# A change to a kernel

A Trainium2 kernel in Tile for eight cores. Each change is traced through the code before it is run; then its result is given, and at the end why.

## The inputs

From the reference program:

~~~python
D_MODEL = 1024
BATCH = 1
SEQ = 1024
DEPTH = 1
CHUNK = 64
N_MEM = 256
EPS = 1e-6
ROPE_THETA = 10000.0
NEG = -1e30
A_HEADS = 4
A_DK = 64
A_DV = 2 * A_DK
A_QK_W = A_HEADS * 2 * A_DK
A_WIDTH = A_HEADS * A_DV
Q_BLOCK = 128
B_HEADS = 8
B_DH = 64
B_WIDTH = B_HEADS * B_DH
B_LEFT_CHUNKS = 8
B_MAX_REL = 256
X_HEADS = 4
X_DH = D_MODEL // X_HEADS
D_FF = -(-(8 * D_MODEL) // (3 * 256)) * 256
OFF_QA = 0
OFF_KA = OFF_QA + A_QK_W
OFF_VA = OFF_KA + A_QK_W
OFF_QB = OFF_VA + A_WIDTH
OFF_KB = OFF_QB + B_WIDTH
OFF_VB = OFF_KB + B_WIDTH
OFF_GA = OFF_VB + B_WIDTH
OFF_GB = OFF_GA + D_MODEL
IN_COLS = OFF_GB + D_MODEL
kernel_name = "hybrid_diffattn_chunkband_memxattn_swiglu"
_drawn_inputs = setup_float32
def setup_float32(seed: int = 0) -> dict:
    key = jax.random.key(0)
    ks = jax.random.split(key, 24)
    nrm = lambda k, shape, sc: jax.random.normal(k, shape, jnp.float32) * sc
    gain = lambda k, shape: 1.0 + 0.05 * jax.random.normal(k, shape, jnp.float32)
    L = DEPTH
    return {
        "x": nrm(ks[0], (BATCH, SEQ, D_MODEL), 1.0),
        "mem": nrm(ks[1], (BATCH, N_MEM, D_MODEL), 1.0),
        "norm_mix_g": gain(ks[2], (L, D_MODEL)),
        "w_in": nrm(ks[3], (L, D_MODEL, IN_COLS), D_MODEL ** -0.5),
        "lam_q1": nrm(ks[4], (L, A_DK), 0.1),
        "lam_k1": nrm(ks[5], (L, A_DK), 0.1),
        "lam_q2": nrm(ks[6], (L, A_DK), 0.1),
        "lam_k2": nrm(ks[7], (L, A_DK), 0.1),
        "subln_g": gain(ks[8], (L, A_DV)),
        "rel_bias": nrm(ks[9], (L, B_HEADS, 2 * B_MAX_REL + 1), 0.1),
        "w_up_a": nrm(ks[10], (L, A_WIDTH, D_MODEL), A_WIDTH ** -0.5),
        "w_up_b": nrm(ks[11], (L, B_WIDTH, D_MODEL), B_WIDTH ** -0.5),
        "w_out": nrm(ks[12], (L, D_MODEL, D_MODEL), D_MODEL ** -0.5),
        "norm_cross_g": gain(ks[13], (L, D_MODEL)),
        "norm_mem_g": gain(ks[14], (L, D_MODEL)),
        "w_cq": nrm(ks[15], (L, D_MODEL, D_MODEL), D_MODEL ** -0.5),
        "w_ckv": nrm(ks[16], (L, D_MODEL, 2 * D_MODEL), D_MODEL ** -0.5),
        "w_co": nrm(ks[17], (L, D_MODEL, D_MODEL), D_MODEL ** -0.5),
        "norm_ffn_g": gain(ks[18], (L, D_MODEL)),
        "w_gate_up": nrm(ks[19], (L, D_MODEL, 2 * D_FF), D_MODEL ** -0.5),
        "w_down": nrm(ks[20], (L, D_FF, D_MODEL), D_FF ** -0.5),
        "norm_final_g": gain(ks[21], (D_MODEL,)),
    }
def setup_float32(seed=0):
    import zlib
    import numpy as np
    out = dict(_drawn_inputs(seed))
    spreads = {}
    factors = {'lam_k1': 4.019,
     'lam_q2': 4.261,
     'rel_bias': 8.0,
     'norm_cross_g': 8.0,
     'norm_mem_g': 7.287,
     'norm_ffn_g': 8.0}
    for name, (base, spread) in spreads.items():
        noise = np.random.default_rng([zlib.crc32(name.encode()), seed]).standard_normal(out[name].shape)
        drawn = base * np.exp(spread * noise) if base else spread * noise
        out[name] = __import__('jax').numpy.asarray(drawn.astype(out[name].dtype))
    for name, factor in factors.items():
        out[name] = (out[name] * factor).astype(out[name].dtype)
    return out
def setup_inputs():
    return {k: jnp.asarray(v).astype(jnp.bfloat16) for k, v in setup_float32(0).items()}
~~~

## The kernel

This version passes the check below. Parts that the changes do not touch are left out, as marked.

~~~python
import numpy as np
import ml_dtypes
from concourse import mybir, bass
from concourse.libnrt import PhysicalAddress, logical_to_physical_core_id, get_dma_mask_from_physical
I32 = mybir.dt.int32
BF = mybir.dt.bfloat16
H = mybir.dt.float16
FR = mybir.dt.float32r
F32 = mybir.dt.float32
ACTF = mybir.ActivationFunctionType
ALU = mybir.AluOpType
AX = mybir.AxisListType
EPS = 1e-6
LAM_INIT = 0.8 - 0.6
def input_shard_spec():
    rows = (None, ("core_a", "core_b", "hbm"), None)
    return {"rel_bias": rows, "x": rows, "w_down": (None, None, "hbm"), "norm_final_g": ("hbm",)}
def _route(arm, src, dst):
    base = arm.logical - arm.logical % 8
    ps, pd = (logical_to_physical_core_id(base + r, 0) for r in (src, dst))
    pa = PhysicalAddress.from_phys(pd, node_id=arm.pa.node_id)
    return pa.rid, pa.pnc, get_dma_mask_from_physical(ps, pd)
# ... lines 23 to 28 left out
    lo = (np.arange(1024) % 128) < 64
# ... lines 30 to 40 left out
def kernel(tc, ins, outs):
    nc = tc.nc
    G8 = [list(range(8))]
# ... lines 44 to 49 left out
    def kp(w, n0=None, n1=None):
        a = w[0].rearrange("(k p) n -> p k n", p=128)
        return a if n0 is None else a[:, :, n0:n1]
    P = tc.tile_pool(name="P", bufs=1)
    pp = P.__enter__()
    PS = tc.tile_pool(name="PS", bufs=1, space=bass.MemoryType.PSUM)
    ps = PS.__enter__()
    def big():
        return ps.tile([128, 1024], F32, tag="big", bufs=3, name="big")
    def sm():
        return ps.tile([128, 512], F32, tag="sm", bufs=2, name="sm")
    def pst(dt):
        return ps.tile([128, 1024], dt, tag="sm", bufs=2, name="pst")
    def wtile(name, dt=BF):
        return pp.tile([128, 8, 1024], dt, tag="W", bufs=8, name=name)
# ... lines 65 to 70 left out
    CH = [(i * 512, min(512, 2816 - i * 512)) for i in range(6)]
    W_gu = {}
    Gr = pp.tile([128, 8, 256], H, name="Gr")
    yAr = pp.tile([128, 8, 128], H, name="yAr")
    yBr = pp.tile([128, 8, 64], H, name="yBr")
    KVr = pp.tile([128, 8, 512], H, name="KVr")
    cm = pp.tile([128, 256], BF, name="cm")
    ident, anti = cm[:, 0:128], cm[:, 128:256]
    id16 = pp.tile([128, 128], H, name="id16")
    id2 = pp.tile([128, 128], BF, name="id2")
    wz = pp.tile([128, 512], BF, name="wz")
    id2h = pp.tile([128, 128], H, name="id2h")
    zero = pp.tile([128, 128], H, name="zero")
    ones = pp.tile([128, 128], H, name="ones")
    onec = pp.tile([128, 1], BF, name="onec")
    gmx = pp.tile([8, 128], BF, name="gmx")
    grow = pp.tile([24, 128], BF, name="grow")
    gf = pp.tile([128, 4, 8], F32, name="gf")
    gb = pp.tile([128, 2, 8], BF, name="gb")
    xoT = pp.tile([128, 8, 128], BF, name="xoT")
    x1T = pp.tile([128, 8, 128], H, name="x1T")
    subg = pp.tile([128, 1], BF, name="subg")
    subf = pp.tile([128, 1], F32, name="subf")
    gfin = pp.tile([128, 512], BF, name="gfin")
    lamt = pp.tile([128, 4, 64], BF, name="lamt")
    lam = pp.tile([128, 8], F32, name="lam")
    EN = mybir.EngineType
    MS = tc.manual_schedule(engines={EN.PE, EN.Activation, EN.DVE, EN.SP, EN.Pool})
# ... lines 99 to 102 left out
    EP = tc.tile_pool(name="E", bufs=1)
    ep = EP.__enter__()
    tab = ep.tile([64, 2, 1024], H, name="tab")
    dgx = ep.tile([128, 128], H, name="dgx")
    x_own = ep.tile([128, 1024], BF, tag="xo", name="x_own")
    rs_own = ep.tile([128, 1], F32, name="rs_own")
    e1 = ep.tile([1, 384], BF, name="e1")
    e1h = ep.tile([1, 768], H, name="e1h")
    e1c = ep.tile([1, 1], F32, name="e1c")
    TB = ep.tile([128, 384], H, name="TB")
    QA = ep.tile([128, 1024], H, name="QA")
    KA = ep.tile([128, 1024], H, name="KA")
    QB = ep.tile([128, 1024], H, name="QB")
    KB = ep.tile([128, 1024], H, name="KB")
    NMA = ep.tile([128, 8, 65], H, name="NMA")
    NMB = ep.tile([128, 8], H, name="NMB")
    VV = ep.tile([128, 8, 193], H, name="VV")
    V_own = xall[:, 7, 512:1024].bitcast(H)
    yB_s = ep.tile([128, 8, 64], H, name="yB_s")
    mraw = xall[:, 0:2, :]
    mT = xall[:, 2:4, :].bitcast(H).rearrange("p a (b f) -> p (a b) f", f=256)
    DR = tc.tile_pool(name="DR", bufs=1, space=bass.MemoryType.DRAM)
    dr = DR.__enter__()
    extd = dr.tile([1, 768], H, name="extd")
    gated = dr.tile([8, 16], H, name="gated")
# ... lines 128 to 137 left out
    for i, off in enumerate([0, 1536, 512, 2048]):
        nc.sync.dma_start(out=Win[:, :, i * 64:(i + 1) * 64], in_=wi[:, :, bass.ds(pid * 64 + off, 64)])
    def load_w(W, n, ks=(0, 2, 4, 6)):
        for a in ks:
            b = a + (1 if len(ks) in (3, 5) else 2)
            nc.sync.dma_start(out=W[:, a:b, :], in_=kp(ins[n])[:, a:b, :])
    def load_gu(j, us=(0, 1), ks=(0, 4)):
        o, n = CH[j]
        if j not in W_gu:
            W_gu[j] = wtile(f"W_gu{j}").rearrange("p k (u n) -> p k u n", u=2)
        for u in us:
            for a in ks:
                b = a + (2 if ks == (0, 2) else 4)
                nc.sync.dma_start(out=W_gu[j][:, a:b, u, 0:n], in_=kp(ins["w_gate_up"], u * 2816 + o, u * 2816 + o + n)[:, a:b])
    gates = []
    def gate(ap):
        gates.append(1)
        nc.sync.dma_start(out=gated[len(gates):len(gates) + 1, :], in_=ap)
    epst = pp.tile([128, 2], F32, name="epst")
    ms0 = ep.tile([128, 8], F32, name="ms0")
    hs = ep.tile([128, 8, 128], H, tag="ys", name="hs")
# ... lines 159 to 164 left out
    def rsqrt_(y, m, eps, n=1):
        w = pool["s"].tile([128, 3, n], F32, tag="nw", bufs=3, name="nw")
# ... lines 167 to 170 left out
        for c in (3.0, 12.0):
# ... lines 172 to 177 left out
            nc.vector.scalar_tensor_tensor(dst, w[:, 2], c, w[:, 1], ALU.subtract, ALU.mult)
    def transp(src, dst, ev):
        p = pst(BF)
        for k in range(8):
            nc.tensor.transpose(p[:, k * 128:(k + 1) * 128], src[:, k * 128:(k + 1) * 128], ident)
        pr = p[:].rearrange("p (k f) -> p k f", k=8)
        if ev == "dve":
            nc.vector.tensor_copy(dst[:, :, :], pr)
        else:
            nc.scalar.copy(dst[:, :, :], pr)
    nc.scalar.activation(ms0[:, 7:8], epst[:, 1:2], ACTF.Sqrt)
    def v3(ap, k=4):
        return ap.rearrange("p (k f) -> p k f", k=k)
    def warm(n):
        p = big()
        for _ in range(n):
            nc.tensor.matmul(p[:, 0:512], wz[:, 0:128], wz[:], start=True, stop=True)
    KS = ((0, 2), (2, 5), (5, 8))
    def norm_T(src, dg, dst, gain, a, b):
        p = sm()
        for k in range(a, b):
            nc.tensor.matmul(p[:, (k - a) * 128:(k - a + 1) * 128], src[:, k * 128:k * 128 + 128], dg, start=True, stop=True)
        nc.vector.tensor_tensor(dst[:, a:b, :], v3(p[:, 0:(b - a) * 128], b - a), gain[:, a:b].unsqueeze(2).to_broadcast([128, b - a, 128]), ALU.mult)
# ... lines 201 to 213 left out
    for i, (a, b) in enumerate(KS):
        norm_T(x_own, dgx[:], hs, gf[:, 0], a, b)
        inc = cc.remote_dma_broadcast_einops(hT[:, :, a * 128:b * 128], hs[:, a:b, :].rearrange("p k f -> p (k f)"), remote_sem=cc.sems[4 + i], repeat="R p f -> S p R f")
        cc.wait_inc(cc.sems[4 + i], inc, acquire=[hT[:, :, a * 128:b * 128]])
    nc.vector.memset(QA[:], 0.0)
    nc.vector.memset(KA[:], 0.0)
# ... lines 220 to 226 left out
    for tile_, side, a, b, row in mask_rows:
# ... lines 228 to 246 left out
    nc.sync.dma_start(out=Win[:, :, 832:960], in_=wk[:, :, bass.ds(pid * 128 + 1024, 128)])
    for i, n in enumerate(["w_up_a", "w_up_b"]):
        for a in (0, 2):
            nc.sync.dma_start(out=W_ups[:, i * 4 + a:i * 4 + a + 2, :], in_=kp(ins[n])[:, a:a + 2, :])
    load_w(W_out, "w_out")
    load_w(W_cq, "w_cq")
    cosT, sinT = tab[:, 0], tab[:, 1]
    raw, pqk = {}, {}
    def proj(half, blk, ks):
        for k in ks:
            nc.tensor.matmul(pqk[half, blk], W_qk[:, k, blk * 128:(blk + 1) * 128], hv[:, half * 4:half * 4 + 4, k, :], start=(k == 0), stop=(k == 7))
    def rcopy(half, blk):
        raw[half, blk] = ep.tile([128, 512], H, tag="raw", bufs=3, name="raw")
        nc.scalar.copy(raw[half, blk][:], pqk[half, blk])
    def rope(half, blk):
        hs_ = slice(half * 512, half * 512 + 512)
        A, B = ((QA, QB), (KA, KB))[blk]
        p = raw[half, blk]
        r1 = ep.tile([64, 512], H, tag="r1", name="r1")
        r2 = ep.tile([64, 512], H, tag="r2", name="r2")
        nc.vector.tensor_tensor(r1[:], p[0:64, :], cosT[:, hs_], ALU.mult)
        nc.vector.tensor_tensor(r2[0:32, :], p[32:64, :], sinT[32:64, hs_], ALU.mult)
        nc.vector.tensor_tensor(r2[32:64, :], p[0:32, :], sinT[0:32, hs_], ALU.mult)
        nc.vector.tensor_tensor(A[0:64, hs_], r1[:], r2[:], ALU.add)
        nc.gpsimd.tensor_copy(B[64:128, hs_], p[64:128, :])
    blocks = [(0, 0), (0, 1), (1, 0), (1, 1)]
    warm(1)
    pgf = sm()
    nc.tensor.matmul(pgf[:, 0:24], grow[:], ident[0:24, 0:24], start=True, stop=True)
    nc.vector.tensor_copy(gf[:, 1:4].rearrange("p a k -> p (a k)"), pgf[:, 0:24])
    warm(1)
# ... lines 278 to 288 left out
    yA_s = ep.tile([128, 8, 128], H, tag="ys", name="yA_s")
    rsm = ep.tile([128, 2], F32, name="rsm")
    rsl = ep.tile([128, 2], F32, name="rsl")
    rsh = ep.tile([128, 2], H, name="rsh")
    rbm = ep.tile([128, 256], F32, name="rbm")
    dgm = ep.tile([128, 2, 2, 128], H, name="dgm")
    def mem_stats(t):
        nc.scalar.activation(xall[:, 5, :], mraw[:, t, :], ACTF.Square, scale=0.5, accum_out=ms0[:, t + 2:t + 3])
    def mem_rstd():
        nc.scalar.activation(rsl[:], ms0[:, 2:4], ACTF.Sqrt, scale=1.0 / 256, bias=epst[:, 0:1])
        nc.scalar.activation(ms0[:, 6:7], epst[:, 1:2], ACTF.Exp)
        nc.vector.reciprocal(rsm[:], rsl[:])
        nc.gpsimd.tensor_copy(rsh[:], rsm[:])
        nc.gpsimd.tensor_tensor(rsl[:], rsm[:], rsh[:], ALU.subtract)
        for t in range(2):
            nc.gpsimd.tensor_scalar(dgm[:, 0, t], id16[:], rsm[:, t:t + 1], None, ALU.mult)
            nc.gpsimd.tensor_scalar(dgm[:, 1, t], id16[:], rsl[:, t:t + 1], None, ALU.mult)
    nc.gpsimd.memset(zero[:], 0.0)
    nc.gpsimd.tensor_scalar(id2h[:], ident, 2.0, None, ALU.mult)
    nc.gpsimd.tensor_scalar(id2[:], ident, 2.0, None, ALU.mult)
    nc.gpsimd.tensor_scalar(gb[:, 0], gf[:, 2, :], 0.5, None, ALU.mult)
    nc.gpsimd.tensor_copy(gb[:, 1], gf[:, 3, :])
    PTA = [ep.tile([128, 1024 - 128 * kt], H, name=f"PTA{kt}") for kt in range(8)]
    def pieces(lo, hi, step=512):
        c = lo
        while c < hi:
            n = min(hi, (c // step + 1) * step)
            yield c, n
            c = n
    def max_A(t):
        w = (t + 1) * 128
        p = big()
        for a, b in pieces(0, w):
            nc.tensor.matmul(p[:, a:b], QA[:, t * 128:(t + 1) * 128], KA[:, a:b], start=True, stop=True)
        nc.vector.tensor_reduce(NMA[:, t, 64:65], p[:, 0:w], AX.X, ALU.max, negate=True)
    def max_B(t):
        k0 = max(0, t - 4)
        w = (t + 1 - k0) * 128
        p = big()
        for a, b in pieces(0, w):
            nc.tensor.matmul(p[:, a:b], QB[:, t * 128:(t + 1) * 128], KB[:, k0 * 128 + a:k0 * 128 + b], start=True, stop=False)
        for kt in range(max(0, t - 2), t + 1):
            d = t - kt
            o = (kt - k0) * 128
            nc.tensor.matmul(p[:, o:o + 128], TB[:, d * 128:(d + 1) * 128], anti, start=False, stop=(o + 128 == w or (o + 128) % 512 == 0))
        nc.vector.tensor_reduce(NMB[:, t:t + 1], p[:, 0:w], AX.X, ALU.max, negate=True)
    def v_proj(t):
        p = sm()
        for i in range(2):
            for k in range(8):
                nc.tensor.matmul(p[:, i * 128:i * 128 + 128], hv[:, t + i, k, :], W_vv[:, k, :], start=(k == 0), stop=(k == 7))
        pv_ = p[:, 0:256].rearrange("p (t f) -> p t f", t=2)
        nc.scalar.copy(v3(V_own, 8)[:, t:t + 2, :], pv_[:, :, 0:64])
        nc.scalar.copy(VV[:, t:t + 2, 129:193], pv_[:, :, 64:128])
    def v_swap():
        for arm in tc.SwitchCoreId([EN.Pool], n=128):
            me = arm.logical % 8
            rid, pnc, mask = _route(arm, me, me ^ 1)
            cc.remote_dma_fused([bass.RemoteDMATransfer(srcs=[bass.Src(V_own)], dsts=[bass.Dst(V_par, rid=rid, pnc=pnc, write_sem=cc.sems[7].sem)], dma_engine_mask=mask)])
        nc.gpsimd.tensor_copy(VV[:, :, 64:128], v3(V_own, 8))
    def v_take():
        cc.wait_inc(cc.sems[7], 16, acquire=[V_par])
        nc.gpsimd.tensor_copy(VV[:, :, 0:64], v3(V_par, 8))
    def aug_A(hq):
        p = sm()
        for i in range(4):
            t = hq * 4 + i
            nc.tensor.matmul(p[0:65, i * 128:(i + 1) * 128], NMA[:, t, :], ident, start=True, stop=True)
        nc.scalar.copy(QA[64:65, hq * 512:(hq + 1) * 512], p[64:65, :])
    def aug_B(hq):
        p = big() if hq else sm()
        for i in range(4):
            t = hq * 4 + i
            nc.tensor.matmul(p[0:1, i * 128:(i + 1) * 128], NMB[:, t:t + 1], ident, start=True, stop=True)
        nc.scalar.copy(QB[0:1, hq * 512:(hq + 1) * 512], p[0:1, 0:512])
    def mem_T(t, a):
        p = pst(BF)
        for k in range(4):
            c = (a * 4 + k) * 128
            nc.tensor.transpose(p[:, k * 128:(k + 1) * 128], mraw[:, t, c:c + 128], ident)
        nc.vector.tensor_tensor(mT[:, a * 4:a * 4 + 4, t * 128:(t + 1) * 128], v3(p[:, 0:512]), gf[:, 1, a * 4:a * 4 + 4].unsqueeze(2).to_broadcast([128, 4, 128]), ALU.mult)
    def mem_rb():
        p = sm()
        for i in range(2):
            nc.tensor.matmul(p[:, 0:256], ones[:], dgm[:, i], start=(i == 0), stop=(i == 1))
        nc.scalar.copy(rbm[:], p[:, 0:256])
    def mem_k():
        p = big()
        for k in range(8):
            nc.tensor.matmul(p[:, 0:256], W_kv[:, k, 0:128], mT[:, k, :], start=(k == 0), stop=(k == 7))
        return p
    def mem_v():
        p2 = big()
        for t in range(2):
            for k in range(8):
                nc.tensor.matmul(p2[:, t * 128:(t + 1) * 128], mT[:, k, t * 128:(t + 1) * 128], W_kv[:, k, 128:256], start=(k == 0), stop=(k == 7))
        return p2
    def mem_kv_ev(p, p2):
        KV_s = ep.tile([128, 512], H, tag="xo", name="KV_s")
        for t in range(2):
            nc.scalar.activation(KV_s[:, 256 + t * 128:384 + t * 128], p2[:, t * 128:(t + 1) * 128], ACTF.Copy, scale=rsm[:, t:t + 1])
        nc.vector.tensor_tensor(KV_s[:, 0:256], p[:, 0:256], rbm[:], ALU.mult)
        inc = cc.remote_dma_broadcast_einops(KVr[:], KV_s[:], remote_sem=cc.sems[3], repeat="R p f -> S p R f")
        cc.wait_inc(cc.sems[3], inc, acquire=[KVr[:]])
    v_proj(0)
    v_proj(2)
# ... lines 395 to 404 left out
    PTB = []
    def PTB_tiles():
        lo = ep.tile([128, 3, 640], H, name="PTB_lo")
        PTB.extend(lo[:, kt, :] for kt in range(3))
        PTB.extend(ep.tile([128, 128 * (min(kt + 4, 7) - kt + 1)], H, name=f"PTB{kt}") for kt in range(3, 8))
        G.append(ep.tile([128, 8, 256], H, name="G_s"))
    G = []
    def st_A(kt):
        w = 1024 - kt * 128
        p = big()
        for a, b in pieces(0, w):
            nc.tensor.matmul(p[:, a:b], KA[:, kt * 128:(kt + 1) * 128], QA[:, kt * 128 + a:kt * 128 + b], start=True, stop=True)
        nc.scalar.activation(PTA[kt][:, :], p[:, 0:w], ACTF.Exp, scale=0.125)
    def st_B(kt):
        w = 128 * (min(kt + 4, 7) - kt + 1)
        p = big()
        for a, b in pieces(0, w):
            nc.tensor.matmul(p[:, a:b], KB[:, kt * 128:(kt + 1) * 128], QB[:, kt * 128 + a:kt * 128 + b], start=True, stop=(a != 0))
        m = min(w, 384)
        nc.tensor.matmul(p[:, 0:m], anti, TB[:, 0:m], start=False, stop=True)
        nc.scalar.activation(PTB[kt][:, :], p[:, 0:w], ACTF.Exp, scale=0.125)
    def g_mm(ab, hh, p=None, ks=range(8)):
        p = p or sm()
        for k in ks:
            nc.tensor.matmul(p[:, 0:512], W_g[:, k, ab * 128:ab * 128 + 128], hv[:, hh * 4:hh * 4 + 4, k, :], start=(k == 0), stop=(k == 7))
        return p, ab, hh
    def g_ev(p, ab, hh):
        nc.scalar.activation(G[0][:, hh * 4:hh * 4 + 4, ab * 128:(ab + 1) * 128], v3(p[:, 0:512]), ACTF.Tanh, scale=0.5)
    rs = ep.tile([128, 16], F32, name="rs")
    def pv(ts, PT, y, lag, w, vo, lo):
        p = sm()
        v = p[:, 0:len(ts) * w].rearrange("p (t f) -> p t f", f=w)
        for i, t in enumerate(ts):
            k0 = max(0, t - lag)
            for kt in range(k0, t + 1):
                o = (t - kt) * 128
                nc.tensor.matmul(v[:, i, :], PT[kt][:, o:o + 128], VV[:, kt, vo:vo + w], start=(kt == k0), stop=(kt == t))
            yield
        n = len(ts)
        r = rs[:, ts[0] + (8 if lo else 0):ts[0] + n + (8 if lo else 0)]
        nc.vector.reciprocal(r, v[:, :, lo:lo + 1].rearrange("p t o -> p (t o)"))
        d = w - 1
        src = v[:, :, 0:d] if lo else v[:, :, 1:w]
        nc.vector.tensor_tensor(y[:, ts[0]:ts[0] + n, :], src, r.unsqueeze(2).to_broadcast([128, n, d]), ALU.mult)
        yield
    def pv_A(ts):
        return pv(ts, PTA, yA_s, 8, 129, 0, 128)
    def pv_B(ts):
        return pv(ts, PTB, yB_s, 4, 65, 128, 0)
    def run(g):
        for _ in g:
            pass
# ... lines 457 to 471 left out
    def lambda_(i):
        l2 = xall[:, 7, 0:256].bitcast(F32).rearrange("p (a f) -> p a f", a=2)
        if i == 0:
            nc.vector.tensor_tensor(l2[:, 0], lamt[:, 0], lamt[:, 1], ALU.mult)
            nc.vector.tensor_tensor(l2[:, 1], lamt[:, 2], lamt[:, 3], ALU.mult)
            nc.vector.tensor_reduce(lam[:, 0:2], l2, AX.X, ALU.add)
        elif i == 1:
            nc.scalar.activation(lam[:, 2:4], lam[:, 0:2], ACTF.Exp)
        else:
            nc.vector.tensor_tensor(lam[:, 4:5], lam[:, 3:4], lam[:, 2:3], ALU.subtract)
            nc.vector.tensor_scalar(lam[:, 5:6], lam[:, 4:5], -LAM_INIT, None, ALU.add)
            nc.vector.tensor_scalar(subf[:], subg[:], 1.0 - LAM_INIT, None, ALU.mult)
    for kt in range(8):
# ... lines 485 to 500 left out
        if kt == 5:
            g_ev(*g0)
            inc = cc.remote_dma_broadcast_einops(Gr[:], G[0][:], remote_sem=cc.sems[0], rearrange="R p S f -> S p R f")
            cc.wait_inc(cc.sems[0], inc, acquire=[Gr[:]])
            gate(G[0][0:1, 7, 240:256])
            load_w(W_co, "w_co", (0, 1, 2))
# ... lines 507 to 512 left out
    run(pv_A([6, 7]))
    inc = cc.remote_dma_broadcast_einops(yAr[:], yA_s[:], remote_sem=cc.sems[1], rearrange="R p S f -> S p R f")
    cc.wait_inc(cc.sems[1], inc, acquire=[yAr[:]])
    gate(yA_s[0:1, 7, 0:16])
    load_w(W_co, "w_co", (3, 4, 5, 6, 7))
# ... lines 518 to 528 left out
    wtmp = ep.tile([128, 12], F32, name="wtmp")
    yv = yAr[:].rearrange("p (h c) f -> p h c f", c=2)
    st_B(4)
    for a in (0, 64):
        nc.vector.scalar_tensor_tensor(o32[:, :, a:a + 64], yv[:, :, 1, a:a + 64], lam[:, 5:6], yv[:, :, 0, 64 - a:128 - a], ALU.mult, ALU.add)
    for h in range(4):
        nc.vector.scalar_tensor_tensor(osq[:, h], o32[:, h], 2.0, o32[:, h], ALU.mult, ALU.mult, accum_out=wtmp[:, 4 + h:5 + h])
    next(pb0)
    st_B(5)
# ... lines 538 to 543 left out
    pgn = big()
    nc.tensor.matmul(pgn[:, 0:512], ones[0:1, :], gfin[0:1, :], start=True, stop=True)
    next(pb1)
    rsqrt_(wtmp[:, 8:12], wtmp[:, 4:8], EPS, 4)
    for h in range(4):
        nc.vector.tensor_scalar(dgo[:, h], id16[:], wtmp[:, 8 + h:9 + h], None, ALU.mult)
    nc.scalar.copy(gfin[:], pgn[:, 0:512])
    run(pb0)
    run(pb1)
    inc = cc.remote_dma_broadcast_einops(yBr[:], yB_s[:], remote_sem=cc.sems[2], rearrange="R p S f -> S p R f")
    cc.wait_inc(cc.sems[2], inc, acquire=[yBr[:]])
    gate(yB_s[0:1, 7, 0:16])
    load_gu(0, (0,), (4,))
    load_gu(0, (1,))
    load_gu(1)
    def up_mm(s_, p, cs):
        for i, c in enumerate(cs):
            for k in range(4):
                nc.tensor.matmul(p[:, i * 128:(i + 1) * 128], W_ups[:, s_ * 4 + k, c * 128:(c + 1) * 128], yT[:, s_ * 4 + k, :], start=(k == 0), stop=(k == 3))
    kp1 = mem_k()
    pto = big()
    for h in range(4):
        nc.tensor.matmul(pto[:, h * 128:(h + 1) * 128], o32[:, h, :], dgo[:, h], start=True, stop=True)
    kp2 = mem_v()
    yT = pp.tile([128, 8, 128], H, name="yT")
    nc.scalar.activation(yT[:, 0:4, :], v3(pto[:, 0:512]), ACTF.Copy, scale=subf[:])
    pu0 = sm()
    up_mm(0, pu0, range(0, 4))
# ... lines 572 to 578 left out
    PS = tc.tile_pool(name="PT", bufs=1, space=bass.MemoryType.PSUM, reuse_waits="tile")
    ps = PS.__enter__()
    def bank(dt=F32):
        return ps.tile([128, 512 if dt == F32 else 1024], dt, tag="bank", bufs=6, name="bank")
    def rbank():
        return ps.tile([128, 512], F32, tag="res", bufs=2, name="rbank")
    LP = tc.tile_pool(name="L", bufs=1, reuse_waits="tile")
    lp = LP.__enter__()
    pool["s"] = lp
    W_dn, dn_w = [], []
    wd = ins["w_down"][0].rearrange("(k p) n -> p k n", p=128)
    def load_dn():
        a = len(W_dn)
        b = min(a + 16, 22)
        w = wtile("W_dn")[:].rearrange("p k (t n) -> p (k t) n", t=2)
        dn_w.append(w)
        W_dn.extend(w[:, i, :] for i in range(b - a))
        for c in range(a, b, 4):
            d = min(c + 4, b)
            nc.sync.dma_start(out=w[:, c - a:d - a, :], in_=wd[:, c:d, :])
    mgT = lp.tile([128, 8, 128], H, tag="s4", name="mgT")
    m1 = lp.tile([128, 8, 128], H, tag="s5", name="m1")
    m2 = lp.tile([128, 8, 128], H, tag="s6", name="m2")
    Gc = Gr[:].rearrange("p r (a f) -> p (r a) f", a=2)
    def up_ev(s_, p, cs):
        n = len(cs)
        sl = slice(cs[0], cs[0] + n)
        mo = (m1, m2)[s_]
        nc.vector.scalar_tensor_tensor(mo[:, sl], Gc[:, s_ * 8 + cs[0]:s_ * 8 + cs[0] + n], 1.0, v3(p[:, 0:n * 128], n), ALU.add, ALU.mult)
        if s_ == 1:
            nc.vector.tensor_tensor(mgT[:, sl], m1[:, sl], m2[:, sl], ALU.add)
    def up(s_, p, cs):
        up_mm(s_, p, cs)
        up_ev(s_, p, cs)
    up_ev(0, pu0, range(0, 4))
    up(0, bank(), range(4, 6))
    ybf = yBr[:].rearrange("p r f -> p (r f)")
    for a in (0, 2):
        pt = bank(H)
        for h in range(2):
            nc.tensor.transpose(pt[:, h * 128:(h + 1) * 128], ybf[:, (a + h) * 128:(a + h + 1) * 128], id16[:])
        (nc.vector.tensor_copy if a else nc.scalar.copy)(yT[:, 4 + a:6 + a, :], v3(pt[:, 0:256], 2))
    up(0, bank(), range(6, 8))
    up(1, bank(), range(0, 4))
    up(1, bank(), range(4, 6))
    up(1, bank(), range(6, 8))
    load_gu(4)
    st = lp.tile([128, 16], F32, name="st")
    def resid0(idm, baseT, hh):
        p = rbank()[:]
        nc.tensor.matmul(p, idm, baseT[:, hh * 4:hh * 4 + 4, :], start=True, stop=False)
        return p
    def resid1(p, W, actT, hh, ks):
        for c in range(4):
            for k in ks:
                cb = hh * 4 + c
                nc.tensor.matmul(p[:, c * 128:(c + 1) * 128], W[:, k, cb * 128:(cb + 1) * 128], actT[:, k, :], start=False, stop=(k == 7 and c == 3))
    def after(ps_, gain, cps, xg, sq, xT):
        lo, hi = slice(0, 4), slice(4, 8)
        for p, sl in zip(ps_, (lo, hi)):
            nc.vector.tensor_tensor(xg[:, sl], v3(p), gain[:, sl].unsqueeze(2).to_broadcast([128, 4, 128]), ALU.mult)
            if sl is lo:
                nc.scalar.activation(xT[:, lo], v3(p), ACTF.Copy, scale=cps)
        nc.scalar.activation(sq[:, hi], v3(ps_[1]), ACTF.Square, scale=cps)
        nc.vector.tensor_tensor(sq[:, lo], xT[:, lo], xT[:, lo], ALU.mult)
        return lambda: nc.scalar.activation(xT[:, hi], v3(ps_[1]), ACTF.Copy, scale=cps)
    def stats(sq, y, p=None):
        p = p or bank()
        for k in range(8):
            nc.tensor.matmul(p[:, 0:1], sq[:, k, :], onec[:], start=(k == 0), stop=(k == 7))
        rsqrt_(y, p[:, 0:1], EPS)
    xg = lp.tile([128, 8, 128], H, tag="s7", name="xg")
    sq = lp.tile([128, 8, 128], BF, tag="s8", name="sq")
    pr = [resid0(id2[:], xoT, hh) for hh in range(2)]
    for hh, ks in ((0, range(0, 4)), (1, range(0, 4)), (0, range(4, 8)), (1, range(4, 8))):
        resid1(pr[hh], W_out, mgT, hh, ks)
    late = after(pr, gb[:, 0], 0.5, xg, sq, x1T)
    load_gu(5)
    qT = lp.tile([128, 8, 128], H, tag="s3", name="qT")
    pc = lp.tile([128, 4, 256], H, tag="s0", name="pc")
    pT = lp.tile([128, 8, 128], H, tag="s1", name="pT")
    oT = lp.tile([128, 8, 128], H, tag="s5", name="oT")
    cmx = lp.tile([128, 4, 4], F32, name="cmx")
    dgh = lp.tile([128, 8, 128], H, tag="s6", name="dgh")
    rc = st[:, 0:1]
    def cq(ps_, h, ks):
        for c in range(2):
            for k in ks:
                nc.tensor.matmul(ps_[c], W_cq[:, k, (h * 2 + c) * 128:(h * 2 + c + 1) * 128], xg[:, k, :], start=(k == 0), stop=(k == 7))
    def qcopy(p, h, c=0, n=2):
        nc.scalar.activation(qT[:, h * 2 + c:h * 2 + c + n, :], v3(p, n), ACTF.Copy, scale=1.0 / 16)
    def halves():
        p = bank()
        return p[:, 0:256], (p[:, 0:128], p[:, 128:256])
    def score(h):
        s = bank()
        for c2 in range(2):
            nc.tensor.matmul(s[:, 0:256], qT[:, h * 2 + c2, :], KVr[:, h * 2 + c2, 0:256], start=(c2 == 0), stop=(c2 == 1))
        return s
    def smax(h, s):
        mx, mb, ls, rl = (cmx[:, h, i:i + 1] for i in range(4))
        nc.vector.tensor_reduce(mx, s[:, 0:256], AX.X, ALU.max, negate=True)
        nc.vector.tensor_scalar(mb, mx, rc, None, ALU.mult)
        nc.scalar.activation(pc[:, h, :], s[:, 0:256], ACTF.Exp, bias=mb, scale=rc, accum_out=ls)
    def sdiag(h):
        nc.vector.reciprocal(cmx[:, h, 3:4], cmx[:, h, 2:3])
        nc.vector.tensor_scalar(dgh[:, h, :], id16[:], cmx[:, h, 3:4], None, ALU.mult)
    def att_T(h):
        pt = bank()
        for m in range(2):
            nc.tensor.matmul(pt[:, m * 128:m * 128 + 128], pc[:, h, m * 128:(m + 1) * 128], dgh[:, h, :], start=True, stop=True)
        nc.scalar.copy(pT[:, h * 2:h * 2 + 2, :], v3(pt[:, 0:256], 2))
    def att_V(h):
        po = bank()
        for c2 in range(2):
            o = c2 * 128
            for m in range(2):
                nc.tensor.matmul(po[:, o:o + 128], KVr[:, h * 2 + c2, 256 + m * 128:384 + m * 128], pT[:, h * 2 + m, :], start=(m == 0), stop=(m == 1))
        nc.vector.tensor_copy(oT[:, h * 2:h * 2 + 2, :], v3(po[:, 0:256], 2))
    qp = [[bank()[:, 0:128] for _ in range(2)] for _ in range(2)]
    for ks in (range(0, 4), range(4, 8)):
        for h in range(2):
            cq(qp[h], h, ks)
            if ks[0]:
                for c in range(2):
                    qcopy(qp[h][c], h, c, 1)
                if h == 0:
                    stats(sq, rc)
    late()
    s0 = score(0)
    q2, q2h = halves()
    cq(q2h, 2, range(8))
    qcopy(q2, 2)
    s1 = score(1)
    smax(0, s0)
    smax(1, s1)
    q3, q3h = halves()
    cq(q3h, 3, range(8))
    sdiag(0)
    s2 = score(2)
    qcopy(q3, 3)
    att_T(0)
    sdiag(1)
    pr = [resid0(id16[:], x1T, 0)]
    att_T(1)
    smax(2, s2)
    s3 = score(3)
    att_V(0)
    smax(3, s3)
    pr.append(resid0(id16[:], x1T, 1))
    att_V(1)
    sdiag(2)
    resid1(pr[0], W_co, oT, 0, [0, 1])
    resid1(pr[1], W_co, oT, 1, [0, 1])
    att_T(2)
    sdiag(3)
    resid1(pr[0], W_co, oT, 0, [2, 3])
    att_V(2)
    att_T(3)
    resid1(pr[1], W_co, oT, 1, [2, 3])
    att_V(3)
    load_dn()
    x2T = lp.tile([128, 8, 128], H, name="x2T")
    xf = lp.tile([128, 8, 128], H, tag="s4", name="xf")
    sq2 = lp.tile([128, 8, 128], BF, tag="s8", name="sq2")
    resid1(pr[0], W_co, oT, 0, [4, 5])
    resid1(pr[0], W_co, oT, 0, [6, 7])
    resid1(pr[1], W_co, oT, 1, range(4, 8))
    after(pr, gb[:, 1], 1.0, xf, sq2, x2T)()
    load_dn()
    aT = lp.tile([128, 22, 128], BF, name="aT")
    rbf = lp.tile([128, 128], F32, name="rbf")
    dgf = lp.tile([128, 128], H, name="dgf")
    every = lp.tile([128, 2, 4, 1024], BF, name="every")
    rs_ev = lp.tile([128, 2, 4, 2], F32, name="rs_ev")
    x2P = dn_w[1][:, 6:8, :].bitcast(H).rearrange("p t (c f) -> p t c f", c=4)
    KB_ = ((0, 8), (8, 16), (16, 20), (20, 22))
    aP = [dn_w[1][:, 8 + i * 4:12 + i * 4, :].rearrange("p (t k) (c f) -> p t (k c) f", t=2, c=4) for i in range(2)]
    aP += [lp.tile([128, 2, b - a, 128], BF, name=f"aP{a}")[:] for a, b in KB_[2:]]
    C2 = tc.collective(replica_groups=G8, shared_outs=[every[:], rs_ev[:], x2P] + aP, sems=7)
    c2 = C2.__enter__()
    c2.wait_entry_barrier(synchronizes=[every[:], rs_ev[:], x2P] + aP)
    def pair_send(a, b):
        i = [n for n, (lo, hi) in enumerate(KB_) if lo <= a and b <= hi][0]
        for arm in tc.SwitchCoreId([EN.Pool], n=128):
            me = arm.logical % 8
            q = me % 2
            rid, pnc, mask = _route(arm, me, me ^ 1)
            def send(src, dst):
                c2.remote_dma_fused([bass.RemoteDMATransfer(srcs=[bass.Src(src)], dsts=[bass.Dst(dst, rid=rid, pnc=pnc, write_sem=c2.sems[i].sem)], dma_engine_mask=mask)])
            dst = aP[i][:, q, a - KB_[i][0]:b - KB_[i][0], :]
            send(aT[:, a:b, :], dst)
            nc.gpsimd.tensor_copy(dst, aT[:, a:b, :])
            if a == 0:
                send(x2T[:, 4 - 4 * q:8 - 4 * q, :], x2P[:, q])
                nc.gpsimd.tensor_copy(x2P[:, q], x2T[:, 4 * q:4 * q + 4, :])
    for j in range(6):
        o, n = CH[j]
        nb = n // 128
        def gu_mm(p, u, cb, ks):
            for k in ks:
                nc.tensor.matmul(p, W_gu[j][:, k, u, cb * 128:(cb + 1) * 128], xf[:, k, :], start=(k == 0), stop=(k == 7))
        pg = [bank() for _ in range(4)] if j == 0 else [bank()]
        if j == 0:
            for ks in (range(0, 4), range(4, 8)):
                for cb in range(4):
                    gu_mm(pg[cb][:, 0:128], 0, cb, ks)
            stats(sq2, st[:, 2:3], rbank())
            nc.vector.tensor_scalar(dgf[:], id16[:], st[:, 2:3], None, ALU.mult)
        else:
            for cb in range(nb):
                gu_mm(pg[0][:, cb * 128:(cb + 1) * 128], 0, cb, range(8))
        pu = bank()
        for cb in range(nb):
            gu_mm(pu[:, cb * 128:(cb + 1) * 128], 1, cb, range(8))
        if j == 0:
            pb_ = rbank()
            nc.tensor.matmul(pb_[:, 0:128], ones[:], dgf[:], start=True, stop=True)
            nc.scalar.copy(rbf[:], pb_[:, 0:128])
        pu = v3(pu[:, 0:n], nb)
        rbb = rbf[:].unsqueeze(1).to_broadcast([128, nb, 128])
        gs = lp.tile([128, 4, 128], H, tag="gs", bufs=2, name="gs")
        ur = lp.tile([128, 4, 128], BF, tag="ur", bufs=2, name="ur")
        th = lp.tile([128, 4, 128], H, tag="th", bufs=2, name="th")
        sg = lp.tile([128, 4, 128], BF, tag="sg", bufs=2, name="sg")
        if j == 0:
            for cb in range(4):
                nc.vector.tensor_tensor(gs[:, cb], pg[cb][:, 0:128], rbf[:], ALU.mult)
        else:
            nc.vector.tensor_tensor(gs[:, 0:nb], v3(pg[0][:, 0:n], nb), rbb, ALU.mult)
        nc.scalar.activation(th[:, 0:nb], gs[:, 0:nb], ACTF.Tanh, scale=0.5)
        nc.vector.tensor_tensor(ur[:, 0:nb], pu, rbb, ALU.mult)
        nc.vector.scalar_tensor_tensor(sg[:, 0:nb], th[:, 0:nb], 1.0, gs[:, 0:nb], ALU.add, ALU.mult)
        nc.vector.tensor_tensor(aT[:, j * 4:j * 4 + nb], sg[:, 0:nb], ur[:, 0:nb], ALU.mult)
        if j != 0 and j != 2:
            pair_send(*KB_[j - 2 if j > 2 else j // 2])
    nc.scalar.activation(st[:, 8:9], epst[:, 1:2], ACTF.Sqrt)
    ms3 = lp.tile([128, 8], F32, name="ms3")
    jk = lp.tile([128, 512], BF, tag="s3", name="jk")
    sx = lp.tile([128, 2, 512], BF, name="sx")
    vq = lp.tile([128, 2], F32, name="vq")
    rq = lp.tile([128, 3, 2, 4], F32, name="rq")
    orow = out[0].rearrange("(r t p) f -> p t r f", t=2, p=128)
    def down(t, cuts):
        for lo, hi in zip(cuts, cuts[1:]):
            n = hi - lo
            p = bank()
            for i, (a, b) in enumerate(KB_):
                if t == 0 and lo == 0:
                    c2.wait_inc(c2.sems[i], (32, 16, 16, 16)[i], acquire=[aP[i]] + ([x2P] if i == 0 else []))
                for k in range(a, b):
                    nc.tensor.matmul(p[:, 0:n], aP[i][:, t, k - a, :], W_dn[k][:, lo:hi], start=(k == 0), stop=(k == 21))
                    if k == 8:
                        for c in range(n // 128):
                            nc.tensor.matmul(p[:, c * 128:(c + 1) * 128], x2P[:, t, lo // 128 + c, :], id2h[:], start=False, stop=False)
            m = ms3[:, t * 4 + lo // 256:t * 4 + lo // 256 + 1]
            nc.scalar.activation(jk[:, 0:n], p[:, 0:n], ACTF.Square, scale=1.0 / 64, accum_out=m)
            if lo == 0:
                nc.vector.tensor_scalar(vq[:, t:t + 1], m, 4.0, 2 * EPS, ALU.mult, ALU.add)
            else:
                nc.vector.scalar_tensor_tensor(vq[:, t:t + 1], m, 4.0, vq[:, t:t + 1], ALU.mult, ALU.add)
            nc.vector.tensor_tensor(sx[:, t, lo:hi], p[:, 0:n], gfin[:, lo:hi], ALU.mult)
    def collect(t, cuts):
        for arm in tc.SwitchCoreId([EN.Pool, EN.SP, EN.DVE, EN.Activation], n=128):
            me = arm.logical % 8
            r, q = me // 2, me % 2
            if me:
                rid, pnc, mask = _route(arm, me, 0)
                sem = c2.sems[4 if t == 0 else 5 if r == 0 else 6]
                def to0(src, dst):
                    c2.remote_dma_fused([bass.RemoteDMATransfer(srcs=[bass.Src(src)], dsts=[bass.Dst(dst, rid=rid, pnc=pnc, write_sem=sem.sem)], dma_engine_mask=mask)])
                for a, b in zip(cuts, cuts[1:]):
                    to0(sx[:, t, a:b], every[:, t, r, q * 512 + a:q * 512 + b])
                to0(vq[:, t:t + 1], rs_ev[:, t, r, q:q + 1])
                continue
            eng = {k: bin(_route(arm, k, 0)[2]).count("1") for k in range(1, 8)}
            for sem, lo, hi in (((4, 0, 4),) if t == 0 else ((5, 0, 1), (6, 1, 4))):
                srcs = [k for k in eng if lo <= k // 2 < hi]
                c2.wait_inc(c2.sems[sem], len(cuts) * sum(eng[k] for k in srcs), acquire=[every[:, t, lo:hi], rs_ev[:, t, lo:hi]])
                if lo == 0:
                    nc.vector.tensor_copy(rs_ev[:, t, 0, 0:1], vq[:, t:t + 1])
                u, v, w = (rq[:, i, t, lo:hi] for i in range(3))
                nc.vector.tensor_tensor(u, rs_ev[:, t, lo:hi, 0], rs_ev[:, t, lo:hi, 1], ALU.add)
                nc.scalar.activation(v, u, ACTF.Sqrt)
                nc.vector.reciprocal(w, v)
                for k in range(lo, hi):
                    row, rstd = every[:, t, k, :], rq[:, 2, t, k:k + 1]
                    if k == 0:
                        nc.vector.tensor_scalar(row[:, 0:512], sx[:, t, :], rstd, None, ALU.mult)
                        nc.vector.tensor_scalar(row[:, 512:1024], row[:, 512:1024], rstd, None, ALU.mult)
                    else:
                        nc.vector.tensor_scalar(row, row, rstd, None, ALU.mult)
                    nc.sync.dma_start(out=orow[:, t, k, :], in_=row)
    down(0, (0, 512))
    collect(0, (0, 512))
    down(1, (0, 384))
    down(1, (384, 512))
    collect(1, (0, 384, 512))
    C2.__exit__(None, None, None)
    MS.__exit__(None, None, None)
    LP.__exit__(None, None, None)
    PS.__exit__(None, None, None)
    P.__exit__(None, None, None)
~~~

## The check

Each version is built for the chip and then run in the instruction-level simulator with its race detector on. The run must end, and the outputs must be finite and agree with the reference within bounds. A version can fail by a data race, a semaphore race, a deadlock, NaN or inf, wrong values, a read of memory that it has not written, or a refusal by the build. The simulator fills memory that was never written with NaN and refuses most reads of bytes that still belong to an earlier tile. Tile gives a tile its slot at its first write; tiles of one tag take their slots in the order in which the code first writes them, while other ready work may be reordered; a deadlock over slots is found when the kernel is built.

## Change 1, to the kernel above

~~~diff
--- before.py
+++ after.py
@@ -749,15 +749,14 @@
     aT = lp.tile([128, 22, 128], BF, name="aT")
     rbf = lp.tile([128, 128], F32, name="rbf")
     dgf = lp.tile([128, 128], H, name="dgf")
-    every = lp.tile([128, 2, 4, 1024], BF, name="every")
-    rs_ev = lp.tile([128, 2, 4, 2], F32, name="rs_ev")
+    every = lp.tile([128, 2, 4, 2, 514], BF, name="every")
     x2P = dn_w[1][:, 6:8, :].bitcast(H).rearrange("p t (c f) -> p t c f", c=4)
     KB_ = ((0, 8), (8, 16), (16, 20), (20, 22))
     aP = [dn_w[1][:, 8 + i * 4:12 + i * 4, :].rearrange("p (t k) (c f) -> p t (k c) f", t=2, c=4) for i in range(2)]
     aP += [lp.tile([128, 2, b - a, 128], BF, name=f"aP{a}")[:] for a, b in KB_[2:]]
-    C2 = tc.collective(replica_groups=G8, shared_outs=[every[:], rs_ev[:], x2P] + aP, sems=7)
+    C2 = tc.collective(replica_groups=G8, shared_outs=[every[:], x2P] + aP, sems=7)
     c2 = C2.__enter__()
-    c2.wait_entry_barrier(synchronizes=[every[:], rs_ev[:], x2P] + aP)
+    c2.wait_entry_barrier(synchronizes=[every[:], x2P] + aP)
     def pair_send(a, b):
         i = [n for n, (lo, hi) in enumerate(KB_) if lo <= a and b <= hi][0]
         for arm in tc.SwitchCoreId([EN.Pool], n=128):
@@ -815,29 +814,27 @@
     nc.scalar.activation(st[:, 8:9], epst[:, 1:2], ACTF.Sqrt)
     ms3 = lp.tile([128, 8], F32, name="ms3")
     jk = lp.tile([128, 512], BF, tag="s3", name="jk")
-    sx = lp.tile([128, 2, 512], BF, name="sx")
-    vq = lp.tile([128, 2], F32, name="vq")
-    rq = lp.tile([128, 3, 2, 4], F32, name="rq")
+    sx = lp.tile([128, 2, 514], BF, name="sx")
+    vq = [sx[:, t, 512:514].bitcast(F32) for t in range(2)]
+    rq = lp.tile([128, 3, 2, 4, 1], F32, name="rq")
     orow = out[0].rearrange("(r t p) f -> p t r f", t=2, p=128)
-    def down(t, cuts):
-        for lo, hi in zip(cuts, cuts[1:]):
-            n = hi - lo
-            p = bank()
-            for i, (a, b) in enumerate(KB_):
-                if t == 0 and lo == 0:
-                    c2.wait_inc(c2.sems[i], (32, 16, 16, 16)[i], acquire=[aP[i]] + ([x2P] if i == 0 else []))
-                for k in range(a, b):
-                    nc.tensor.matmul(p[:, 0:n], aP[i][:, t, k - a, :], W_dn[k][:, lo:hi], start=(k == 0), stop=(k == 21))
-                    if k == 8:
-                        for c in range(n // 128):
-                            nc.tensor.matmul(p[:, c * 128:(c + 1) * 128], x2P[:, t, lo // 128 + c, :], id2h[:], start=False, stop=False)
-            m = ms3[:, t * 4 + lo // 256:t * 4 + lo // 256 + 1]
-            nc.scalar.activation(jk[:, 0:n], p[:, 0:n], ACTF.Square, scale=1.0 / 64, accum_out=m)
-            if lo == 0:
-                nc.vector.tensor_scalar(vq[:, t:t + 1], m, 4.0, 2 * EPS, ALU.mult, ALU.add)
-            else:
-                nc.vector.scalar_tensor_tensor(vq[:, t:t + 1], m, 4.0, vq[:, t:t + 1], ALU.mult, ALU.add)
-            nc.vector.tensor_tensor(sx[:, t, lo:hi], p[:, 0:n], gfin[:, lo:hi], ALU.mult)
+    def down_mm(p, t, lo, hi, ks):
+        n = hi - lo
+        for k in ks:
+            i = [a <= k < b for a, b in KB_].index(True)
+            nc.tensor.matmul(p[:, 0:n], aP[i][:, t, k - KB_[i][0], :], W_dn[k][:, lo:hi], start=(k == 0), stop=(k == 21))
+            if k == 7:
+                for c in range(n // 128):
+                    nc.tensor.matmul(p[:, c * 128:(c + 1) * 128], x2P[:, t, lo // 128 + c, :], id2h[:], start=False, stop=False)
+    def down_ev(p, t, lo, hi):
+        n = hi - lo
+        m = ms3[:, t * 4 + lo // 256:t * 4 + lo // 256 + 1]
+        nc.scalar.activation(jk[:, 0:n], p[:, 0:n], ACTF.Square, scale=1.0 / 64, accum_out=m)
+        if lo == 0:
+            nc.vector.tensor_scalar(vq[t], m, 4.0, 2 * EPS, ALU.mult, ALU.add)
+        else:
+            nc.vector.scalar_tensor_tensor(vq[t], m, 4.0, vq[t], ALU.mult, ALU.add)
+        nc.vector.tensor_tensor(sx[:, t, lo:hi], p[:, 0:n], gfin[:, lo:hi], ALU.mult)
     def collect(t, cuts):
         for arm in tc.SwitchCoreId([EN.Pool, EN.SP, EN.DVE, EN.Activation], n=128):
             me = arm.logical % 8
@@ -846,34 +843,42 @@
                 rid, pnc, mask = _route(arm, me, 0)
                 sem = c2.sems[4 if t == 0 else 5 if r == 0 else 6]
                 def to0(src, dst):
-                    c2.remote_dma_fused([bass.RemoteDMATransfer(srcs=[bass.Src(src)], dsts=[bass.Dst(dst, rid=rid, pnc=pnc, write_sem=sem.sem)], dma_engine_mask=mask)])
-                for a, b in zip(cuts, cuts[1:]):
-                    to0(sx[:, t, a:b], every[:, t, r, q * 512 + a:q * 512 + b])
-                to0(vq[:, t:t + 1], rs_ev[:, t, r, q:q + 1])
+                    return bass.RemoteDMATransfer(srcs=[bass.Src(src)], dsts=[bass.Dst(dst, rid=rid, pnc=pnc, write_sem=sem.sem)], dma_engine_mask=mask)
+                moves = [to0(sx[:, t, a:b], every[:, t, r, q, a:b]) for a, b in zip(cuts, cuts[1:])]
+                for m in moves:
+                    c2.remote_dma_fused([m])
                 continue
             eng = {k: bin(_route(arm, k, 0)[2]).count("1") for k in range(1, 8)}
             for sem, lo, hi in (((4, 0, 4),) if t == 0 else ((5, 0, 1), (6, 1, 4))):
                 srcs = [k for k in eng if lo <= k // 2 < hi]
-                c2.wait_inc(c2.sems[sem], len(cuts) * sum(eng[k] for k in srcs), acquire=[every[:, t, lo:hi], rs_ev[:, t, lo:hi]])
+                c2.wait_inc(c2.sems[sem], (len(cuts) - 1) * sum(eng[k] for k in srcs), acquire=[every[:, t, lo:hi]])
                 if lo == 0:
-                    nc.vector.tensor_copy(rs_ev[:, t, 0, 0:1], vq[:, t:t + 1])
+                    nc.vector.tensor_copy(every[:, t, 0, 0, 512:514].bitcast(F32), vq[t])
                 u, v, w = (rq[:, i, t, lo:hi] for i in range(3))
-                nc.vector.tensor_tensor(u, rs_ev[:, t, lo:hi, 0], rs_ev[:, t, lo:hi, 1], ALU.add)
+                nc.vector.tensor_tensor(u, every[:, t, lo:hi, 0, 512:514].bitcast(F32), every[:, t, lo:hi, 1, 512:514].bitcast(F32), ALU.add)
                 nc.scalar.activation(v, u, ACTF.Sqrt)
                 nc.vector.reciprocal(w, v)
                 for k in range(lo, hi):
-                    row, rstd = every[:, t, k, :], rq[:, 2, t, k:k + 1]
+                    row, rstd = every[:, t, k, :, 0:512], rq[:, 2, t, k, :]
                     if k == 0:
-                        nc.vector.tensor_scalar(row[:, 0:512], sx[:, t, :], rstd, None, ALU.mult)
-                        nc.vector.tensor_scalar(row[:, 512:1024], row[:, 512:1024], rstd, None, ALU.mult)
+                        nc.vector.tensor_scalar(row[:, 0, :], sx[:, t, 0:512], rstd, None, ALU.mult)
+                        nc.vector.tensor_scalar(row[:, 1, :], row[:, 1, :], rstd, None, ALU.mult)
                     else:
                         nc.vector.tensor_scalar(row, row, rstd, None, ALU.mult)
-                    nc.sync.dma_start(out=orow[:, t, k, :], in_=row)
-    down(0, (0, 512))
-    collect(0, (0, 512))
-    down(1, (0, 384))
-    down(1, (384, 512))
-    collect(1, (0, 384, 512))
+                    nc.sync.dma_start(out=orow[:, t, k, :].rearrange("p (q f) -> p q f", q=2), in_=row)
+    for i in range(4):
+        c2.wait_inc(c2.sems[i], (32, 16, 16, 16)[i], acquire=[aP[i]] + ([x2P] if i == 0 else []))
+    pd = [bank() for _ in range(3)]
+    down_mm(pd[0], 0, 0, 512, range(0, 8))
+    down_mm(pd[1], 1, 0, 384, range(0, 7))
+    down_mm(pd[0], 0, 0, 512, range(8, 22))
+    down_ev(pd[0], 0, 0, 512)
+    collect(0, (0, 514))
+    down_mm(pd[1], 1, 0, 384, range(7, 22))
+    down_ev(pd[1], 1, 0, 384)
+    down_mm(pd[2], 1, 384, 512, range(0, 22))
+    down_ev(pd[2], 1, 384, 512)
+    collect(1, (0, 384, 514))
     C2.__exit__(None, None, None)
     MS.__exit__(None, None, None)
     LP.__exit__(None, None, None)
~~~

### Trace

1. The diff by hunk.
   - Hunk 1: `every` becomes `[128, 2, 4, 2, 514]` BF. `rs_ev` goes, also from `shared_outs` and from the entry barrier list.
   - Hunk 2: `sx` grows to 514 columns, `vq` becomes two F32 views of columns 512:514, and `rq` gets a trailing 1. `down` splits into `down_mm` and `down_ev`. The x2P matmuls move from k == 8 to k == 7.
   - Hunk 3: the sends in `collect` lose the separate statistics transfer, and the wait factor becomes `len(cuts) - 1`. Statistics are read through bitcasts of `every`. The output row is `[128, 2, 512]`.
   - Hunk 3, tail: the four waits on sems 0..3 come first, three `bank` tiles serve, and part of the t = 1 work moves ahead of the end of t = 0.

2. Space. Old `every` is 2·4·1024·2 = 16384 bytes per partition and `rs_ev` is 2·4·2·4 = 64, in total 16448. New `every` is 2·4·2·514·2 = 16448. Old `sx` plus `vq` is 2048 + 8, and new `sx` is 2056. `rq` keeps 24 floats. Data bytes are unchanged, and one fewer padded tile exists in each pair.

3. Are the F32 views aligned? `sx[:, t, 512:514]` starts at byte t·1028 + 1024, which is 1024 or 2052; both are multiples of 4. In `every` the statistic of (t, r, q) starts at ((t·4 + r)·2 + q)·1028 + 1024, again a multiple of 4. The step over r is 1028 BF elements, or 514 floats, a whole number. The partition row is 8224 BF or 4112 floats. The Trainium skill's SBUF page asks only for a start at a multiple of the element size, so these operands are legal.

4. Shapes in `collect`. `every[:, t, lo:hi, 0, 512:514].bitcast(F32)` has shape [128, hi-lo, 1]. `rq[:, i, t, lo:hi]` on the new five-dimensional tile gives [128, hi-lo, 1] as well. `rq[:, 2, t, k, :]` is [128, 1], a per-partition scalar. `row` is [128, 2, 512], and `orow[...]` rearranged by q = 2 is [128, 2, 512]. `row[:, 0, :]` and `sx[:, t, 0:512]` are both [128, 512]. All agree.

5. Does every statistic have a writer before its read?
   - On core k > 0, `down_ev` writes `vq[t]`, that is, `sx` columns 512:514. The last move covers 0:514 for t = 0 and 384:514 for t = 1, so its source includes the statistic.
   - For t = 1 the first write is at lo = 0 by `tensor_scalar`, and the update is at lo = 384. Both precede `collect(1, ...)` in the code and overlap the source view, so the send depends on the update.
   - On core 0, `every[:, t, 0, 0, 512:514]` is filled by `tensor_copy(..., vq[t])` before the sum.
   - Rows r = 0..3, q = 0, 1 are otherwise filled by cores 1..7. Columns 0:512 of (r, q) = (0, 0) are written from `sx` before the store. No byte is read unwritten.

6. Semaphore counts.
   - Core k now sends `len(cuts) - 1` transfers. With (0, 514) that is one, and the wait asks `1 * sum(eng[k])`. With (0, 384, 514) it is two, and the wait asks 2 times the sum.
   - For t = 0 all seven cores use sem 4. For t = 1, core 1 alone (r = 0) uses sem 5 and cores 2..7 use sem 6, with `lo <= k // 2 < hi` selecting exactly those.
   - In the old code the factor `len(cuts)` counted one extra transfer for `vq`; that transfer is gone. Each wait is for the full total on its own semaphore, so no partial count can satisfy it.

7. The four waits up front: can they close a cycle?
   - `pair_send` runs at j = 1, 3, 4, 5 with KB_[0], KB_[1], KB_[2], KB_[3], all before the waits in the code. Sem 0 gets two sends (a == 0 adds x2P), hence 32; the others get one, hence 16.
   - The sends need `aT` and `x2T`, which never depend on a `down` matmul. Each core therefore sends to its partner without waiting for the partner's pair sends. Earlier waiting costs time, but no cycle appears.
   - The acquires cover every `aP[i]` and `x2P` before the first reader.

8. Accumulation order.
   - `down_mm(pd[0], 0, 0, 512, range(0, 8))` does k = 0 with start, then up to k = 7 and the four x2P matmuls. `range(8, 22)` finishes with stop at 21.
   - `pd[1]` does k = 0..6, then later 7 (with three x2P matmuls over columns 0:384) through 21. `pd[2]` does all, with x2P block 384 // 128 = 3 for one c.
   - For k = 16, `.index(True)` gives i = 2 and column 0; for k = 21, i = 3 and column 1. Each product is added once.

9. Two groups are open at once: does the start of `pd[1]` clear `pd[0]`? A `bank` tile is 512 F32 = 2 KiB, one whole bank. The Trainium skill's PSUM page limits the clearing to the one bank holding the output, so `pd[0]` keeps its bits. Interleaving in separate banks is sound. `down_ev(pd[0])` reads a bank that no remaining matmul writes.

10. Slots. `bank` has six buffers. First writes come in order pd[0], pd[1], pd[2]. Earlier holders, the j = 4 and 5 gate and up tiles, have DVE readers emitted before. No reader of an older tile waits on a `down` result, so no slot cycle forms.

11. `collect(0)` stands between PE pieces. Its switch covers Pool, SP, DVE and Activation, so PE is not part of it. Core 0's wait on sem 4 needs the other cores' t = 0 results only. Those need core 0's pair sends for core 1, already issued. The t = 1 evacuation on core 0 follows that wait, and no other core waits for it.

12. Overwrites. The t = 0 transfer reads `sx[:, 0, 0:514]` while t = 1 writes `sx[:, 1, ...]`, bytes 1028 onward: disjoint. Remote writes for t = 1 land in `every[:, 1, ...]`, disjoint from the t = 0 rows being scaled. In-place `tensor_scalar` has identical source and destination patterns, so the half-overlap hazard of the 2-port modes does not occur.

13. Is the statistic harmed by travelling as BF? The transfer's source and destination have one dtype, so there is no cast and the four bytes arrive unchanged. The low half of a float, seen as bfloat16, has an all-ones exponent in about one value of 256, so some would look like NaN or inf to a checker that tests DMA payloads by dtype. No compute instruction reads those columns as BF: the scalings use 0:512 and the sum uses F32 views. The printed code does not show a payload test, so this stays an uncertainty rather than a finding.

14. Numerics. vq[t] is still 4·m + 2·EPS, plus 4·m for the second cut, in F32. The column order of `every` rows, q then f, matches the old q·512 + f. The move of x2P by one k only changes rounding order.

15. Weighing. Counts, shapes, banks and writers all agree. The riskiest new access is the F32 statistic carried inside the BF transfer; `every[:, t, lo:hi, 0, 512:514].bitcast(F32)` reads it back at aligned bytes after the full-count wait. The remaining doubt is a finite check on the DMA's BF view. The forecast is a pass.

Verdict before the run: it passes the check (chance of passing: 70 in 100).

### Result

The version produced NaN or inf.

~~~text
concourse.bass_interp.WorkerFailure: Worker process crashed during simulation: 6 (exit code 1), 7 (exit code 1), 8 (exit code 1)
Worker 6 raised bass_rust.NonfiniteError: sx_3204 has 1 nan elements, 0.006009615384615385%
(The other workers' errors are in this exception's `raised`, and on stderr.)
~~~

## Trying a fix

Step 13 found it: the float statistic travels through a BF view. The message's 1 nan at 0.006009615384615385% means 16640 elements, 128 times 130, the t = 1 source `sx[:, t, 384:514]`. Both ends need an integer view of the same bytes.

~~~diff
--- before.py
+++ after.py
@@ -845,5 +845,5 @@
                 def to0(src, dst):
                     return bass.RemoteDMATransfer(srcs=[bass.Src(src)], dsts=[bass.Dst(dst, rid=rid, pnc=pnc, write_sem=sem.sem)], dma_engine_mask=mask)
-                moves = [to0(sx[:, t, a:b], every[:, t, r, q, a:b]) for a, b in zip(cuts, cuts[1:])]
+                moves = [to0(sx[:, t, a:b].bitcast(I32), every[:, t, r, q, a:b].bitcast(I32)) for a, b in zip(cuts, cuts[1:])]
                 for m in moves:
                     c2.remote_dma_fused([m])
~~~

An I32 view has no NaN pattern and carries every byte unchanged. The cuts 0, 384 and 514 and the strides 514 and 1028 are even, so each view starts on four bytes and covers whole words. The transfers, their count and the semaphore totals stay. The new risk is a dtype restriction on the remote transfer, or a fault in core 0's later gathering that the crash hid; both look small. Chance of passing: 88 in 100.

The patched version passed the check.

The run confirms that the program passes with I32 views at both ends; it was not run on a chip. The transfers move the same bytes, so the patch only quieted the check and gives up no part of the change.

"Both ends need an integer view" is too strong. An F32 view of the same bytes is finite too, and no run tested the destination's view alone. The printed code shows no other place to mend.

## Why change 1 failed

The deciding rule comes from the message: the simulator tests a transfer's values by the dtype of the view. The low half of a finite float32 can read as a bfloat16 NaN. Before the change, `vq` and `rs_ev` were F32 tiles with a send of their own, and the BF sends held only computed bfloat16 values.

Only the simulator's check objects, and the printed code shows no fault that a chip would meet: the copy has one dtype on both sides, and the code reads those bytes only as F32 views.

The trace in hindsight. Step 13 reached the cause, then closed with "The printed code does not show a payload test". The check lists "NaN or inf" as a failure of its own, beside wrong values, and that should have weighed more. The rate it had worked out decides the rest: 7 senders × 2 halves × 128 partitions give 1792 low halves, and at 1 in 256 about 7 are non-finite. A test by dtype would almost surely fire.

Step 7 says that "Earlier waiting costs time". `c2.wait_inc` by default executes nothing; later accesses to the acquired buffers wait.

Step 10 names the earlier holders wrongly: with six `bank` slots in rotation, the three `pd` tiles would follow the two of j = 3 and the gate tile of j = 4, not j = 4 and 5. Its finding of no slot cycle stands.

To carry over. When a change packs float32 bits into a bfloat16 tile and sends them under the bfloat16 view, count the low halves that read as NaN or inf; an integer view has no such values, and a float32 view of finite statistics and packed finite bfloat16 pairs has none either.
